# A change to a kernel

A Trainium2 kernel in Tile. Each change is traced through the code before it is run; then its result is given, and at the end why.

## The inputs

From the reference program:

~~~python
D_MODEL = 1024
BATCH = 1
SEQ = 2048
DEPTH = 1
N_META = 16
D_MIX = D_MODEL
GLA_HEADS = 4
GLA_DK = D_MIX // 4 // GLA_HEADS
GLA_DV = D_MIX // 2 // GLA_HEADS
GLA_RANK = 16
GLA_TAU = 16.0
GLA_CHUNK = 64
GLA_PAD = GLA_CHUNK - N_META
SWA_HEADS = 8
SWA_KV_HEADS = 2
SWA_GROUP = SWA_HEADS // SWA_KV_HEADS
SWA_HD = D_MIX // 2 // SWA_HEADS
SWA_WINDOW = 128
SWA_BLOCK = 128
ROPE_DIM = SWA_HD // 4
ROPE_THETA = 500000.0
D_FF = 4 * D_MODEL
EPS = 1e-5
IN_SIZES = (GLA_HEADS * GLA_DK,
            GLA_HEADS * GLA_DK,
            GLA_HEADS * GLA_DV,
            GLA_HEADS * GLA_DV,
            GLA_RANK,
            SWA_HEADS * SWA_HD,
            SWA_KV_HEADS * SWA_HD,
            SWA_KV_HEADS * SWA_HD)
D_IN = sum(IN_SIZES)
kernel_name = "hybrid_gla_swa_sink_meta_layer"
_drawn_inputs = setup_inputs
def setup_inputs(seed: int = 0) -> dict:
    key = jax.random.key(seed)
    ks = jax.random.split(key, 14)
    f32 = jnp.float32
    nrm = lambda k, shape, s: jax.random.normal(k, shape, f32) * s
    return {
        "x": nrm(ks[0], (BATCH, SEQ, D_MODEL), 1.0),
        "meta_tokens": nrm(ks[1], (N_META, D_MODEL), 1.0),
        "norm_mix_w": 1.0 + nrm(ks[2], (DEPTH, D_MODEL), 0.02),
        "w_in": nrm(ks[3], (DEPTH, D_MODEL, D_IN), D_MODEL ** -0.5),
        "w_gate_up": nrm(ks[4], (DEPTH, GLA_RANK, GLA_HEADS * GLA_DK), GLA_RANK ** -0.5),
        "b_gate": nrm(ks[5], (DEPTH, GLA_HEADS * GLA_DK), 0.1),
        "gla_norm_w": 1.0 + nrm(ks[6], (DEPTH, GLA_DV), 0.02),
        "sinks": nrm(ks[7], (DEPTH, SWA_HEADS), 1.0),
        "w_out": nrm(ks[8], (DEPTH, D_MIX, D_MODEL), D_MIX ** -0.5),
        "norm_ff_w": 1.0 + nrm(ks[9], (DEPTH, D_MODEL), 0.02),
        "w_ff1": nrm(ks[10], (DEPTH, D_MODEL, D_FF), D_MODEL ** -0.5),
        "w_ff2": nrm(ks[11], (DEPTH, D_FF, D_MODEL), D_FF ** -0.5),
        "final_norm_w": 1.0 + nrm(ks[12], (D_MODEL,), 0.02),
    }
def setup_inputs(seed=0):
    import zlib
    import numpy as np
    out = dict(_drawn_inputs(seed))
    spreads = {}
    factors = {'norm_mix_w': 3.112,
     'b_gate': 2.82,
     'gla_norm_w': 6.356,
     'sinks': 64.0,
     'norm_ff_w': 10.108,
     'final_norm_w': 8.265}
    for name, (base, spread) in spreads.items():
        noise = np.random.default_rng([zlib.crc32(name.encode()), seed]).standard_normal(out[name].shape)
        drawn = base * np.exp(spread * noise) if base else spread * noise
        out[name] = __import__('jax').numpy.asarray(drawn.astype(out[name].dtype))
    for name, factor in factors.items():
        out[name] = (out[name] * factor).astype(out[name].dtype)
    return out
~~~

## The kernel

This version passes the check below. Parts that the changes do not touch are left out, as marked.

~~~python
# ... lines 1 to 4 stand in the diff
from concourse import mybir
F32 = mybir.dt.float32
F32R = mybir.dt.float32r
U8 = mybir.dt.uint8
U32 = mybir.dt.uint32
AF = mybir.ActivationFunctionType
ALU = mybir.AluOpType
PSUM = bass.MemoryType.PSUM
DRAM = bass.MemoryType.DRAM
P = 128
D = 1024
L = 2048
KT = 8
NM = 16
NB = 512
TB = L // NB
# ... lines 21 to 24 left out
VH = 328
LEVELS = (64, 32, 16, 8, 4, 2, 1)
JOINT = 24
PLAIN = 32 - JOINT
GROUPS = [list(range(0, 8))] + ([list(range(8, PLAIN))] if PLAIN > 8 else [])
HALF_WAY = 3
# ... lines 31 to 36 stand in the diff
    def __init__(self, tc, a, out):
        self.tc, self.nc, self.a, self.out = tc, tc.nc, a, out
    def consts(self, cp):
# ... lines 40 to 42 left out
        self.nmix, self.nff, self.nfin = t[:, 0:8], t[:, 8:16], t[:, 16:24]
        self.sinks, self.hsel, self.gn, self.hmask = t[:, 24:32], t[:, 32:34], t[:, 34:35], t[:, 35:39]
        self.ones = cp.tile([P, P], F32, name="ones", tag="ones")
        nc.vector.memset(self.ones, 1.0)
# ... lines 47 to 50 left out
        ps = self.px.tile([P, NB], F32, name="warm", tag="sx")
        for _ in range(n):
# ... lines 53 to 74 left out
    def sumsq_add(self, src, acc, kt, n=NB, parts=P, fast=False):
        nc = self.nc
        if kt == 0:
            nc.scalar.activation(acc, src, AF.Square)
            return
        s = self.np_.tile([P, NB], F32, name="sq", tag="sq", bufs=3)[:parts, :n]
        nc.scalar.activation(s, src, AF.Square)
        (nc.vector if fast else nc.gpsimd).tensor_tensor(acc, acc, s, ALU.add)
    def rstd_bc(self, acc, n=NB, last=None):
        nc = self.nc
        ps = self.px.tile([P, NB], F32, name="psn", tag="sx")[:, :n]
        nc.tensor.matmul(ps, lhsT=self.ones, rhs=acc, start=True, stop=last is None)
        if last is not None:
            nc.tensor.matmul(ps, lhsT=self.ones, rhs=last, start=False, stop=True)
        return self.rsqrt_of(ps, n)
    def rsqrt_of(self, ps, n=NB):
        rb = self.np_.tile([P, NB], F32, name="rb", tag="rb", bufs=3)[:, :n]
        self.normed = self.rsqrt(self.np_, ps, n, 1.0 / D, rb), self.exped
        return rb
# ... lines 94 to 96 left out
        ps = self.px.tile([P, NB], F32, name="psn", tag="sx")[:n, :m]
        for j, acc in enumerate(accs):
            nc.tensor.matmul(ps[:, j : j + 1], lhsT=acc, rhs=self.ones[:, :1], start=True, stop=True)
        self.rsqrt(self.np_, ps, m, 1.0 / D, out, parts=n)
    def split_w(self, src, n=1024, key=None):
        nc, wp = self.nc, self.wp
        raw = wp.tile([P, 1024], F32, name="raw", tag="raw")[:, :n]
# ... lines 104 to 107 left out
        wh = wp.tile([P, 1024], F32R, name="wh", tag="wh")[:, :n]
        wl = wp.tile([P, 1024], F32R, name="wl", tag="wl")[:, :n]
# ... lines 110 to 112 left out
        if key not in self.low_at:
            nc.vector.tensor_tensor(wl, raw, wh.bitcast(F32), ALU.subtract)
            if key:
                at = self.low_at[key] = len(self.low_at)
                nc.sync.dma_start(out=self.lows[at, :, :n], in_=wl.bitcast(F32))
        return wh, wl
    def unit(self, name, dt=F32R, pool=None):
        pool = pool or self.ap_
        return pool.tile([P, 1024], dt, name=name, tag=pool.name)
# ... lines 122 to 124 left out
    def halves(self, name, dt, keep=None):
        rest = []
        def half():
            if not rest:
                t = self.unit(name, dt)
                if keep is not None:
                    keep.append(t)
                rest.extend((t[:, :NB], t[:, NB:]))
            return rest.pop(0)
        return half
# ... lines 135 to 139 left out
    def mm3(self, ps, wh, wl, ah, al, first, last, skip=False):
        nc = self.nc
        nc.tensor.matmul(ps, lhsT=wh, rhs=ah, start=first, stop=False, skip_group_check=skip)
        nc.tensor.matmul(ps, lhsT=wl, rhs=ah, start=False, stop=False, skip_group_check=skip)
        nc.tensor.matmul(ps, lhsT=wh, rhs=al, start=False, stop=last, skip_group_check=skip)
    def product(self, w, act, nk=KT, k0=0, n=NB, pool=None):
        wh, wl = w
        pool, tag = pool or (self.pd, "d")
        ps = pool.tile([P, NB], F32, name="psd", tag=tag)[:, :n]
# ... lines 149 to 154 left out
    def meta_prep(self, cp):
# ... lines 156 to 170 left out
        for kt in range(KT // 2):
            t = self.mp.tile([P, 48], F32R, name=f"umd{kt}", tag=f"umd{kt}")
            nc.vector.tensor_scalar(t, self.ones[:, :48], 0.0, None, ALU.mult)
            lo, d = xm[:, KT + kt, :], xm[:, 2 * KT + kt, :]
# ... lines 175 to 193 left out
    def in_prep(self, blk, between=()):
        nc, a = self.nc, self.a
        acc = self.np_.tile([P, NB], F32, name="acc", tag="acc", bufs=2)
# ... lines 197 to 211 left out
        ps = self.pd.tile([P, NB], F32, name="psd", tag="d")[:, :48]
# ... lines 213 to 224 left out
        st = sp.tile([P, NB], F32, name="st", tag="st", bufs=3)
# ... lines 226 to 246 left out
            pt = self.px.tile([P, NB], F32, name="psn", tag="sx")
# ... lines 248 to 254 left out
        u, accs, rb, ws, xs = [[], []], [], [], [], {}
# ... lines 256 to 264 left out
            t = wp.tile([P, 768], F32, name="raw", tag="w0", bufs=4)
# ... lines 266 to 269 left out
            h = wp.tile([P, 768], F32R, name="wh", tag="h0", bufs=5)[:, :n]
            l = wp.tile([P, 768], F32R, name="wl", tag="l0", bufs=5)[:, :n]
# ... lines 272 to 283 left out
                accs.append(self.np_.tile([P, NB], F32, name="acc", tag="acc", bufs=2))
# ... lines 285 to 289 left out
        raw = {}
# ... lines 291 to 297 left out
        raw[1, 1] = load_w(2, 4)
# ... lines 299 to 303 left out
        raw[1] = raw[1, 1]
# ... lines 305 to 342 left out
    def in_proj(self, hf, sp, pools=None):
        nc, a = self.nc, self.a
        u, rb, accs, cs = [], [], [], []
# ... lines 346 to 390 left out
                    st = sp.tile([P, NB], F32, name="st", tag="st", bufs=3)[:, :VH]
# ... lines 392 to 396 left out
        first, last = range(F_Q, F_Q + 3), range(NFEAT - 3, NFEAT)
# ... lines 398 to 495 left out
        for _ in cover:
            pass
        later = [lambda f=f, v=v: f(v) for f in (rest(7, "12"), fourth, rest(5, "11")) for v in range(2)]
# ... lines 499 to 516 left out
        wh, wl = (self.wp.tile([P, 1024], F32R, name=n, tag=n)[:, : 2 * VH] for n in ("wh", "wl"))
# ... lines 518 to 586 left out
        def store(tok, ch, ps, other=None):
            st = sp.tile([P, NB], F32, name="st", tag="st", bufs=3)[:, :VH]
            if other is None:
                nc.scalar.activation(st, ps, AF.Copy, scale=rt[:, tok : tok + 1])
            else:
                STT(st, ps, rt[:, tok : tok + 1], other, ALU.mult, ALU.add)
            nc.sync.dma_start(out=self.vals[tok, :, ch * VH : (ch + 1) * VH], in_=st)
        order = [(p, i) for p in (1, 2, 6, 7, 4, 5, 3) for i in range(2)]
        at = 2
        def ahead(n):
            nonlocal at
            while at < min(n, len(order)):
                prepare(*order[at])
                at += 1
# ... lines 601 to 604 left out
        one, two, three = {}, {}, {}
# ... lines 606 to 663 left out
        wh = self.wp.tile([P, 1024], F32R, name="wh", tag="wh")
        wl = self.wp.tile([P, 1024], F32R, name="wl", tag="wl")
# ... lines 666 to 680 left out
        lo, up = slice(0, NB), slice(NB, 1024)
# ... lines 682 to 773 left out
        lo, up = slice(0, 64), slice(64, P)
# ... lines 775 to 780 left out
        h1 = kr[up, 2, cols].bitcast(F32)
# ... lines 782 to 792 left out
        blk, j = b // 4, b % 4
# ... lines 794 to 804 left out
        lo, up = slice(0, 64), slice(64, P)
# ... lines 806 to 828 left out
        for _ in range(START):
# ... lines 830 to 885 left out
        st = sp.tile([P, 8, 4], F32, name="sst", tag="sst", bufs=2)
# ... lines 887 to 895 left out
        hs = slice(4 * kv, 4 * kv + 4)
# ... lines 897 to 954 left out
        lo, up = slice(0, 64), slice(64, P)
# ... lines 956 to 986 left out
        ps = self.pd.tile([P, NB], F32, name="lr", tag="d")
# ... lines 988 to 995 left out
        ps = self.gpsum("z")
# ... lines 997 to 1004 left out
        at, n = 0, 512
# ... lines 1006 to 1025 left out
        ps = self.gpsum("kT")
# ... lines 1027 to 1033 left out
        ps = self.gpsum("kv")
# ... lines 1035 to 1049 left out
        wh = gp.tile([P, 256], F32R, name="wgh", tag="kT", bufs=1)
# ... lines 1051 to 1054 left out
        front, last = self.gla_front(gp, self.gla_gates(0, gp)), L // 256 - 1
# ... lines 1056 to 1071 left out
        for _ in gates:
# ... lines 1073 to 1099 left out
        for _ in outs:
# ... lines 1101 to 1115 left out
        for _ in gates:
# ... lines 1117 to 1125 left out
        ps = self.gpsum("lv")
# ... lines 1127 to 1172 left out
        ps = self.pd.tile([P, NB], F32, name="dg", tag="d")
# ... lines 1174 to 1223 left out
    def gla_out(self, b, gp, AT, qB, kT, v, eB):
# ... lines 1225 to 1232 left out
        st = gp.tile([P, 2, 4], F32, name="gst", tag="gst")
# ... lines 1234 to 1247 left out
        ps = self.outer(kT, v, P)
# ... lines 1249 to 1259 left out
        rf = r.rearrange("p a b -> p (a b)")
# ... lines 1261 to 1272 left out
    def load_mix(self, blks, mx, pool=None):
        nc = self.nc
        for i, blk in enumerate(blks):
# ... lines 1276 to 1278 left out
                t = self.wp.tile([P, 1024], F32, name="mx", tag="raw")
# ... lines 1280 to 1288 left out
    def start_mix(self, blks, pool=None):
        mx = []
        return self.load_mix(blks, mx, pool), mx
    def out_proj(self, blk, mx, halloc, acc, after=None, ws=()):
        nc, a = self.nc, self.a
        hs = []
        for m in range(KT):
            w = ws[m] if m < len(ws) else self.split_w(a["wo"][m].rearrange("p k c -> p (k c)"), key=("wo", m))
            h = halloc()
            nc.sync.dma_start(out=h, in_=a["x"][blk, :, m, :])
            ps = yield from self.product(w, lambda k: mx[k])
            nc.vector.tensor_tensor(h, h, ps, ALU.add)
            self.sumsq_add(h, acc, m, fast=True)
            hs.append(h)
            if after:
                after(m, h)
            yield
        return hs
    def acc_tile(self):
        return self.np_.tile([P, NB], F32, name="acc", tag="acc", bufs=2)
    def trunk(self, blk, ahead_of, hid_unit, last):
        nc, a = self.nc, self.a
        ahead, mx = self.ahead or self.start_mix([blk])
        for _ in ahead:
            pass
        self.ahead = None
        acc = self.acc_tile()
        units = []
        def keep(m, h):
            nc.sync.dma_start(out=self.hmid[blk, :, m, :], in_=h)
        hs = yield from self.out_proj(blk, mx[0], self.halves("h", F32, units), acc, keep)
        f = []
        for m in range(KT):
            f.append(self.pair("f"))
# ... lines 1323 to 1336 stand in the diff
                self.rms.append(rb[0])
            r = self.np_.tile([P, NB], F32, name="fr", tag="sq", bufs=3)
            nc.vector.scalar_tensor_tensor(r, ps, 0.0, rb[0], ALU.max, ALU.mult)
            nc.scalar.activation(r, r, AF.Square)
            t = hid_unit(ff)
            h, l = t[:, :NB], t[:, NB:]
            nc.scalar.activation(h, r, AF.Copy)
            nc.vector.tensor_tensor(l, r, h.bitcast(F32), ALU.subtract)
            if last and ff in groups[0]:
                nc.sync.dma_start(out=self.held[ff], in_=t.bitcast(F32))
# ... lines 1347 to 1359 stand in the diff
            for m in range(KT):
                w = self.split_w(lambda t: self.w2_load(t, group, m), len(group) * P, ("w2", g, m))
                ps = yield from self.product(w, lambda k: hid[group[k]], len(group))
                nc.vector.tensor_tensor(hs[m], hs[m], ps, ALU.add)
                if g == len(groups) - 1:
                    if m % 2:
                        nc.sync.dma_start(out=self.hpart[blk, :, m - 1 : m + 1, :], in_=two(units[m // 2]))
                    if not last and m >= 2:
# ... lines 1368 to 1375 stand in the diff
        for g, group in enumerate(groups):
            until = group[-1] + 2 if g < len(groups) - 1 else group[-1] + 1
            while done < until:
                yield from up(done)
# ... lines 1380 to 1402 stand in the diff
        wl = self.wp.tile([P, 1024], F32R, name="wl", tag="wl")
        nc.scalar.activation(wh, src, AF.Copy)
        return (wh, wl), lambda: nc.vector.tensor_tensor(wl, src, wh.bitcast(F32), ALU.subtract)
    def w2_load(self, t, group, m):
        at = 0
        while at < len(group):
            k = group[at] % 8
            n = min(8 - k, len(group) - at)
            src = self.a["w2"][group[at] // 8, m, :, k : k + n, :].rearrange("p k c -> p (k c)")
# ... lines 1412 to 1429 stand in the diff
            self.nc.sync.dma_start(out=u.bitcast(F32), in_=self.held[len(hid)])
            hid.append((u[:, :NB], u[:, NB:]))
    def normed_tile(self, t, u, rb):
        for k in range(2):
            h = t[:, k * NB : (k + 1) * NB]
            m = 2 * u + k
            self.nc.vector.scalar_tensor_tensor(h, h, self.nff[:, m : m + 1], rb, ALU.mult, ALU.mult)
    def stage(self, blks, ax, hb, pq, spots):
        nc = self.nc
        ops = {n: [] for n in range(1, 8)}
        hu = [[], []]
        st = dict(blks=blks, ax=ax, hb=hb, pq=pq, ops=ops, hu=hu, rb=[])
        def op_hi(n, src):
            h, l = self.unit("oh", F32R, spots[n].pop(0)), self.unit("ol", F32R, spots[n].pop(0))
            nc.scalar.activation(h, src, AF.Copy)
            for c in (slice(0, NB), slice(NB, 1024)):
                ops[n].append((h[:, c], l[:, c]))
            return lambda: nc.vector.tensor_tensor(l, src, h.bitcast(F32), ALU.subtract)
        def normed(j, u):
            self.normed_tile(hu[j][u], u, st["rb"][j])
# ... lines 1450 to 1509 stand in the diff
            self.w2_load(raw, GROUPS[0], m)
        else:
            self.nc.sync.dma_start(out=raw, in_=self.a["wo"][m].rearrange("p k c -> p (k c)"))
    def cov_low(self, st, m):
        wl = st.setdefault("cov_wl", {})[m] = self.wp.tile([P, 1024], F32R, name="wl", tag="wl")
        if m > 1:
            at = self.low_at[("w2", 0, m) if st["tail"] else ("wo", m)]
            self.nc.sync.dma_start(out=wl.bitcast(F32), in_=self.lows[at])
        return wl
    def cov_split(self, st, m):
        nc = self.nc
        wh = self.wp.tile([P, 1024], F32R, name="wh", tag="wh")
        wl = st.get("cov_wl", {}).pop(m, None) or self.cov_low(st, m)
        st["cov_wl"].pop(m, None)
        raw = st["cov_raw"].pop(m)
        nc.scalar.activation(wh, raw, AF.Copy)
# ... lines 1526 to 1572 stand in the diff
        nc, a = self.nc, self.a
        tail, blks, ax, hb, pq = (st[n] for n in ("tail", "blks", "ax", "hb", "pq"))
        hu, rb, ops, op_hi, normed = (st[n] for n in ("hu", "rb", "ops", "op_hi", "normed"))
# ... lines 1576 to 1581 stand in the diff
        def raw_tile(name):
            return self.wp.tile([P, 1024], F32, name=name, tag="raw")
        def w_load(j, i):
# ... lines 1585 to 1588 left out
        def hi_a(j):
            w, W[j]["lo_a"] = w_hi(W[j]["r0"])
# ... lines 1591 to 1612 left out
        lows = {}
        def hi(n, u, src):
            lows[n, u] = op_hi(n, src)
        b11, b21, b12, b22 = hu[0][:2], hu[0][2:], hu[1][:2], hu[1][2:]
        t1 = [None, None]
# ... lines 1618 to 1620 left out
        def sum_2(u):
            TT(b11[u], b22[u], t1[u], ALU.subtract)
            hi(6, u, b11[u])
        def sum_3(u):
            TT(b12[u], b22[u], b12[u], ALU.subtract)
        def sum_4(u):
            TT(b21[u], b21[u], b11[u], ALU.subtract)
        add_up = lambda: (sums(0), sum_d(0))
        now = 0
        chain = [
            (1.23, 0, lambda: sum_1(0)),
            (1.23, 0, lambda: sum_2(0)),
            (1.23, 0, lambda: sum_1(1)),
# ... lines 1634 to 1647 stand in the diff
            (0, 0, lambda: hi_b(0)),
            (1.23, 6, lambda: W[0]["lo_b"]()),
            (0, 0, lambda: hi(7, 0, b12[0]), 16),
            (0, 0, lambda: hi(7, 1, b12[1])),
            (0, 0, lambda: hi_c(0)),
            (1.23, 7, lambda: lows[7, 0]()),
            (1.23, 5, lambda: W[0]["lo_c"]()),
            (1.23, 7, lambda: lows[7, 1]()),
            (0, 0, lambda: hi_d(0), 17),
            (0, 0, lambda: hi(4, 0, b21[0])),
            (0.69, 8, lambda: W[0]["lo_d"]()),
            (0, 0, lambda: hi(4, 1, b21[1]), 18),
            (1.23, 4, lambda: lows[4, 0]()),
            (1.23, 4, lambda: lows[4, 1]()),
            (0, 0, lambda: hi(3, 0, b22[0]), 19),
            (0, 0, lambda: hi(3, 1, b22[1])),
# ... lines 1664 to 1677 stand in the diff
            budget += us
            while chain and budget >= chain[0][0] and (len(chain[0]) < 4 or now >= chain[0][3]):
                cost, _, fn = chain.pop(0)[:3]
                budget -= cost
                fn()
# ... lines 1683 to 1698 stand in the diff
            if i % 2 == 0:
                if i // 2 + 1 < 8:
                    self.cov_split(st, i // 2 + 1)
                if i // 2 + 2 < 8 and i // 2 + 2 not in st["cov_raw"]:
# ... lines 1703 to 1752 stand in the diff
                c = slice(k * P, (k + 1) * P)
                self.mm3(ps, wh[:, c], wl[:, c], h, l, first and k == 0, k == 3, True)
        def relu2(x):
            nc.scalar.activation(x, x, AF.Relu)
            nc.scalar.activation(x, x, AF.Square)
        def bank(i):
            pool, tag = ((self.pd, "d"), (pq, "q"))[i]
# ... lines 1760 to 1775 left out
        def close_2(o):
            TT(o["u2"], o["c11"], o["t5"], ALU.add)
            o["t4"], _ = self.pair("t4", F32)
            TT(o["t4"], o["s"], o["u2"], ALU.subtract)
        if tail:
            W2 = Second(self, ax, hb, pq, ((0, 1, 2, 3), (4, 5, 6)), 0, 0, hops, (self.hres[0], self.hres[1]))
            W2.add_last()
# ... lines 1783 to 1790 stand in the diff
            mids = old is not None and old["j"] < full
            for slot, (n, b) in enumerate(((1, "b0"), (6, "b1"), (2, "b0"), (5, "b2"), (7, "b1"), (4, "b3"), (3, "b2"))):
                if n in (5, 4):
                    o[b] = bank(n == 4)
                todo = plan[min(j, 1)][slot] if nxt else ""
# ... lines 1796 to 1798 left out
                if mids and slot == 2:
                    to_ops(old, ((0, "c00"), (1, "s"), (2, "c11")))
                if mids and slot == 3:
# ... lines 1802 to 1855 left out
                if slot == 5:
# ... lines 1857 to 1859 left out
                if "c" in todo:
                    hi_c(j + 1)
# ... lines 1862 to 1869 stand in the diff
        close_0(old)
        W2.prepare_lo(1)
        while later:
            later.pop(0)()
        if not tail:
            to_ops(old, ((1, "s"), (2, "c11")))
            W2.job(0, lambda: (close_1(old), to_ops(old, ((4, "t5"), (6, "t3")))), front=True)
# ... lines 1877 to 1886 stand in the diff
    def last_down(self, blks, hs, units, hid, ws, rest, pq):
        nc = self.nc
        pools = ((self.pd, "d"), (pq, "q"))
        def final(nb, c, acc, sq=None):
            n = c.stop - c.start
            rf = self.rstd_bc(acc[:, c], n, sq)
            yield
            for m in (0, 1, 4, 5):
                h = units[nb][m % 2][m // 4].rearrange("p (two c) -> p two c", two=2)[:, :, c]
                o = self.unit("o", F32).rearrange("p (k c) -> p k c", k=1024 // n)[:, :2, :]
                nc.vector.tensor_tensor(o, h, rf.unsqueeze(1).to_broadcast([P, 2, n]), ALU.mult)
# ... lines 1898 to 1900 left out
        for nb, c in [(0, slice(0, NB)), (1, slice(0, 256)), (1, slice(256, NB))]:
            n = c.stop - c.start
            tail = nb == 1 and c.stop == NB
# ... lines 1904 to 1939 left out
        for _ in todo:
            pass
    def drive(self, dense, until=lambda: False):
        for _ in dense:
            self.mix_stage()
            if until():
                return
    def mix_stage(self):
        for s in list(self.streams):
            if next(s, self) is self:
# ... lines 1950 to 1953 left out
    def run(self):
        tc, nc = self.tc, self.nc
        nc.scalar.preload_act_table_set("natural_log_exp_and_others")
# ... lines 1957 to 1963 stand in the diff
        self.half_way = False
        with (
            tc.tile_pool(name="scratch", bufs=1, space=DRAM) as dr,
            tc.tile_pool(name="const", bufs=1) as cp,
            tc.tile_pool(name="norm", bufs=1) as self.np_,
            tc.tile_pool(name="wts", bufs=3) as self.wp,
            tc.tile_pool(name="acts", bufs=16) as self.ap_,
            contextlib.ExitStack() as rest,
            tc.tile_pool(name="pd", bufs=3, space=PSUM) as self.pd,
            tc.tile_pool(name="px", bufs=2, space=PSUM) as self.px,
        ):
            self.feat = dr.tile([TB, P, NFEAT, NB], F32, name="feat", tag="feat")
            self.vals = dr.tile([L // P, P, VC], F32, name="vals", tag="vals")
            self.mix = dr.tile([TB, P, KT, NB], F32, name="mix", tag="mix")
            self.hres = dr.tile([2, P, KT, NB], F32, name="hres", tag="hres")
            self.hops = dr.tile([7, 7, P, 2, NB], F32, name="hops", tag="hops")
            self.hops_j = dr.tile([JOINT // 4, 7, P, 2, NB], F32, name="hops_j", tag="hops_j")
            self.hmid = dr.tile([2, P, KT, NB], F32, name="hmid", tag="hmid")
            self.hpart = dr.tile([2, P, KT, NB], F32, name="hpart", tag="hpart")
# ... lines 1983 to 1989 stand in the diff
            sa = left.enter_context(tc.tile_pool(name="sa", bufs=1, side="right"))
            metas = contextlib.ExitStack()
            self.mp = metas.enter_context(tc.tile_pool(name="mp", bufs=1, side="right"))
            with (
                tc.tile_pool(name="w0", bufs=1) as w0,
                tc.tile_pool(name="pe", bufs=3, space=PSUM) as pe,
# ... lines 1996 to 1998 left out
            with (
                tc.tile_pool(name="tw", bufs=16) as self.tw,
                tc.tile_pool(name="vw", bufs=1) as self.vw,
                tc.tile_pool(name="pe", bufs=3, space=PSUM) as self.pe,
# ... lines 2003 to 2006 left out
            with (
                tc.tile_pool(name="pm", bufs=1, space=PSUM) as self.pm,
                tc.tile_pool(name="mixc", bufs=1) as mc,
                tc.tile_pool(name="swa", bufs=1) as sp,
                tc.tile_pool(name="gla", bufs=1) as gp,
            ):
# ... lines 2013 to 2023 left out
                hb = self.hb = rest.enter_context(tc.tile_pool(name="hb", bufs=5, side="right"))
                hid_unit = lambda ff: self.unit("hid", F32R, hb if ff % 9 < 5 else self.ap_)
                self.drive(self.trunk(0, lambda: self.start_mix([1]), hid_unit, False))
                last = self.trunk(1, None, lambda ff: self.unit("hid", F32R), True)
                self.drive(last, lambda: self.half_way)
                self.need_mix(16)
            with (
                tc.tile_pool(name="ax", bufs=16) as ax,
                tc.tile_pool(name="pq", bufs=3, space=PSUM) as pq,
            ):
# ... lines 2034 to 2040 stand in the diff
        (0, 0, False, "c21", ALU.add),
        (3, 3, False, "c21", ALU.add),
# ... lines 2043 to 2048 left out
    def __init__(self, lay, ax, hb, pq, groups, flip, k0, hops, srcs):
        self.lay, self.nc, self.a, self.ax, self.hb, self.pq = lay, lay.nc, lay.a, ax, hb, pq
        self.w_hi, self.k0, self.hops, self.srcs = lay.w_hi, k0 // 2, hops, srcs
# ... lines 2052 to 2054 left out
        for pairs in groups:
# ... lines 2056 to 2067 left out
        self.R, self.B, self.w, self.b, self.acc, self.low = {}, {}, {}, {}, {}, {}
# ... lines 2069 to 2083 left out
        for s in range(2, len(self.steps)):
            self.job(s - self.AHEAD, self.prepare, s)
        for u in range(2):
            self.job(3 * n, self.sum_acc, "f", "e", "f", u)
            self.job(3 * n + 1, self.sum_acc, "e", "e", "x", u)
        self.hid, self.ws, self.raw = [None] * 4, [None] * 8, {}
    def add_last(self):
        for k, at in enumerate((34, 36, 39, 40)):
            self.job(at - 4, self.load_hid, k)
            self.job(at, self.split_hid, k)
# ... lines 2094 to 2117 stand in the diff
    def load_r(self, kp, quad):
        t = self.R[kp, quad] = self.lay.unit("rw", F32, self.ax)
        k = 2 * (self.k0 + kp)
        src = self.a["w2q"][k : k + 2, :, quad * NB : (quad + 1) * NB]
        self.nc.sync.dma_start(out=two(t), in_=src.rearrange("k p c -> p k c"))
    def load_b(self, s):
        st = self.steps[s]
        t = self.B[s] = self.lay.unit("b", F32)
        self.nc.sync.dma_start(out=two(t), in_=self.hops[st["kp"], st["op"]])
    def load_acc(self, name, j, odd, pool=None):
        self.acc[name] = []
# ... lines 2129 to 2146 left out
        self.hid[k] = self.split(self.raw["h", k])
# ... lines 2148 to 2158 left out
    def sum_4(self, kp):
        self.combine(kp, 1, 1, 0, ALU.subtract)
# ... lines 2161 to 2163 left out
        st = self.steps[s]
# ... lines 2165 to 2176 left out
    def before(self, slot):
        if slot % 2 == 0:
            self.do(slot // 2)
        if slot == -4:
            self.prepare_hi(0)
        elif slot == -2:
            self.prepare_lo(0)
            self.prepare_hi(1)
    def do(self, at):
        for fn in self.jobs.pop(at, ()):
            fn()
    def run(self):
        lay, nc = self.lay, self.nc
        pools = ((lay.pd, "d"), (self.pq, "q"))
# ... lines 2191 to 2196 left out
        for s, st in enumerate(self.steps):
# ... lines 2198 to 2212 left out
        acc = self.acc
        tiles = {n: [acc[n][m // 2][:, (m % 2) * NB : (m % 2 + 1) * NB] for m in range(4)] for n in ("c11", "c21", "e", "f")}
        hs = [[None] * KT for _ in range(2)]
# ... lines 2216 to 2218 left out
        rest = [lambda: evict(*read)]
# ... lines 2220 to 2274 left out
    hs = np.zeros((P, 2), np.float32)
# ... lines 2276 to 2293 left out
~~~

## The check

Each version is built for the chip and then run in the instruction-level simulator with its race detector on. The run must end, and the outputs must be finite and agree with the reference within bounds. A version can fail by a data race, a semaphore race, a deadlock, NaN or inf, wrong values, a read of memory that it has not written, or a refusal by the build. The simulator fills memory that was never written with NaN and refuses most reads of bytes that still belong to an earlier tile. Tile gives a tile its slot at its first write; tiles of one tag take their slots in the order in which the code first writes them, while other ready work may be reordered; a deadlock over slots is found when the kernel is built.

## Change 1, to the kernel above

~~~diff
--- before.py
+++ after.py
@@ -1,4 +1,5 @@
 import contextlib
+import itertools
 import numpy as np
 import concourse.bass as bass
 import concourse.tile as tile
@@ -31,6 +32,8 @@
 F_SK, F_SQ, F_Q, F_K, F_R = 0, 1, 5, 7, 9
 NFEAT = 13
 START, PACE = 9, 9
+HU = ((12, 9), (10, 7), (7, 4), (5, 2))
+HELD = ((3, (1, 1, 0)), (2, (1, 1, 0)), (1, (1, 0)))[:]
 def two(t):
     return t.rearrange("p (k c) -> p k c", k=2)
 class Layer:
@@ -1323,14 +1326,14 @@
             self.split_scaled(hs[m], self.nff[:, m : m + 1], f[m])
         rb = []
         hid = {}
-        early = self.early_steps = self.early()
+        early = self.early() if last else None
         ws = []
         def weights(ff):
             return self.split_w(a["w1"][ff].rearrange("p k c -> p (k c)"), key=("w1", ff))
         def up(ff):
             w = ws.pop() if ws else weights(ff)
             ps = yield from self.product(w, lambda k: f[k])
-            if last and HALF_WAY - 2 < ff < PLAIN - 1:
+            if last and 0 < ff < PLAIN - 1:
                 ws.append(weights(ff + 1))
             if not rb:
                 rb.append(self.rstd_bc(acc))
@@ -1347,13 +1350,8 @@
             else:
                 hid[ff] = h, l
             if last:
-                self.half_way = ff >= HALF_WAY
-                if ff <= HALF_WAY:
+                for _ in range(8 // PLAIN):
                     next(early, None)
-                    next(early, None)
-                else:
-                    for _ in range(3):
-                        next(self.prefetch, None)
             yield
         def down(g):
             group = groups[g]
@@ -1368,8 +1366,6 @@
                         self.ahead = self.ahead or ahead_of()
                         for _ in range(2 if len(group) < 8 else 3):
                             next(self.ahead[0], None)
-                if last:
-                    next(self.prefetch, None)
                 yield
         groups = GROUPS
         done = 0
@@ -1380,23 +1376,10 @@
                 done += 1
             if g or not last:
                 yield from down(g)
-    def outputs(self, blk, tiles):
-        nc = self.nc
-        acc = self.acc_tile()
-        for m in range(KT):
-            self.sumsq_add(tiles[m], acc, m, fast=True)
-            if m % 2:
-                yield
-        rf = self.rstd_bc(acc)
-        yield
-        for m in range(KT + 1):
-            if m < KT:
-                h = tiles[m]
-                nc.vector.scalar_tensor_tensor(h, h, self.nfin[:, m : m + 1], rf, ALU.mult, ALU.mult)
-            if m:
-                nc.sync.dma_start(out=self.out[blk, :, m - 1, :], in_=tiles[m - 1])
-            if m % 2 == 0:
-                yield
+        if last:
+            for _ in early:
+                pass
+            yield from self.third()
     def w_hi(self, src):
         nc = self.nc
         wh = self.wp.tile([P, 1024], F32R, name="wh", tag="wh")
@@ -1412,18 +1395,33 @@
             self.nc.sync.dma_start(out=t[:, at * P : (at + n) * P], in_=src)
             at += n
     def early(self):
-        nc = self.nc
-        self.hu0, (self.mix2, self.mx2) = [], self.start_mix([2], lambda k: self.hb if k < 5 else self.ap_)
-        for u in range(4):
-            t = self.unit("hu", F32)
-            nc.sync.dma_start(out=two(t), in_=self.hmid[0, :, 2 * u : 2 * u + 2, :])
-            self.hu0.append(t)
-        yield
-        for u in range(6):
-            next(self.mix2)
-            if u < 4:
-                self.normed_tile(self.hu0[u], u, self.rms[0])
-            yield
+        mix, self.mx2 = self.start_mix([2], lambda k: self.hb if k < 5 else self.ap_)
+        yield from mix
+    def third(self):
+        nc = self.nc
+        self.hu = [[], []]
+        def before():
+            for blk in range(2):
+                for u in range(4):
+                    t = self.unit("hu", F32)
+                    nc.sync.dma_start(out=two(t), in_=self.hmid[blk, :, 2 * u : 2 * u + 2, :])
+                    self.hu[blk].append(t)
+                yield
+            for blk in range(2):
+                for u in range(4):
+                    self.normed_tile(self.hu[blk][u], u, self.rms[blk])
+                    if u % 2:
+                        yield
+        self.prefetch = before()
+        units = []
+        def after(m, h):
+            if m % 2:
+                nc.sync.dma_start(out=self.hres[0, :, m - 1 : m + 1, :], in_=two(units[m // 2]))
+            self.half_way = m >= HALF_WAY
+            for _ in range(2):
+                next(self.prefetch, None)
+        self.acc2 = self.acc_tile()
+        yield from self.out_proj(2, self.mx2[0], self.halves("h", F32, units), self.acc2, after)
     def held_units(self, hid, pools):
         for pool in pools:
             u = self.unit("hid", F32R, pool)
@@ -1450,60 +1448,34 @@
         st.update(op_hi=op_hi, normed=normed)
         return st
     def joint_pair(self, blks, ax, hb, pq):
-        nc, a = self.nc, self.a
-        spots = {1: [ax] * 4, 2: [ax] * 4, 6: [ax] * 4, 5: [None] * 4, 7: [hb] * 4, 4: [hb, ax, None, None], 3: [ax] + [None] * 3}
+        spots = {
+            1: [hb] * 4, 2: [ax] * 4, 6: [ax] * 4, 5: [None] * 4, 7: [ax] * 4,
+            4: [hb, ax, None, None], 3: [ax] + [None] * 3,
+        }
         st = self.stage(blks, ax, hb, pq, spots)
         st.update(tail=False, rb=self.rms, t1=[None, None])
-        for _ in self.early_steps:
-            pass
-        st["mx"], mix = self.mx2, self.mix2
-        hu = st["hu"]
-        hu[0] += self.hu0
-        self.hu0 = None
-        def load():
-            for u in range(4):
-                t = self.unit("hu", F32, ax)
-                nc.gpsimd.dma_start(out=two(t), in_=self.hmid[blks[1], :, 2 * u : 2 * u + 2, :])
-                hu[1].append(t)
-        def norm(u):
-            st["normed"](1, u)
-            st["normed"](1, u + 1)
-        def op(n, u):
-            st["op_hi"](n, hu[0][u])()
-            st["op_hi"](n, hu[0][u + 1])()
-        def prefetch():
-            load()
-            for _ in range(3):
-                next(mix, None)
-                yield
-            op(1, 0)
-            next(mix, None)
-            yield
-            norm(0)
-            yield
-            norm(2)
-            yield
-            op(2, 2)
-            yield
-            for _ in mix:
-                yield
-        self.prefetch = prefetch()
+        for j in range(2):
+            st["hu"][j] += self.hu[j]
+        self.hu = None
+        mix, st["mx"] = self.start_mix([3], ax)
+        self.prefetch = itertools.chain(self.prefetch, mix)
         return st
     def joint_run(self, st):
-        nc = self.nc
+        for _ in self.prefetch:
+            pass
         for m in range(3):
             self.cov_load(st, m)
         self.cov_split(st, 0)
-        for _ in self.prefetch:
-            pass
-        st["hid"], st["units"], st["acc"] = st["mx"][0], [], self.acc_tile()
-        for u in range(4):
-            t = self.unit("h", F32)
-            nc.sync.dma_start(out=two(t), in_=self.a["x"][2, :, 2 * u : 2 * u + 2, :])
-            st["units"].append(t)
-        st["hs"] = [st["units"][m // 2][:, (m % 2) * NB : (m % 2 + 1) * NB] for m in range(KT)]
+        st["hid"], st["units"], st["acc"], st["hs"] = st["mx"][0], [], self.acc_tile(), []
+        for u in range(2):
+            self.cov_unit(st, u)
         with self.tc.manual_schedule():
             self.ordered(st)
+    def cov_unit(self, st, u):
+        t = self.unit("h", F32)
+        self.nc.sync.dma_start(out=two(t), in_=self.a["x"][3, :, 2 * u : 2 * u + 2, :])
+        st["units"].append(t)
+        st["hs"] += [t[:, :NB], t[:, NB:]]
     def cov_load(self, st, m):
         raw = st.setdefault("cov_raw", {})[m] = self.wp.tile([P, 1024], F32, name="raw", tag="raw")
         if st["tail"]:
@@ -1526,47 +1498,16 @@
         if m < 2:
             nc.vector.tensor_tensor(wl, raw, wh.bitcast(F32), ALU.subtract)
         st.setdefault("cov_w", {})[m] = wh, wl
-    def tail_pair(self, blks, ax, hb, pq):
-        nc, a = self.nc, self.a
-        spots = {1: [ax] * 4, 2: [ax] * 4, 6: [ax] * 4, 5: [ax] * 3 + [None], 7: [hb] * 4, 4: [hb] + [None] * 3, 3: [None] * 4}
+    def tail_stage(self, blks, ax, hb, pq):
+        spots = {
+            1: [hb] * 4, 2: [ax] * 3 + [None], 6: [None] * 4, 5: [ax, ax, None, None], 7: [ax] * 4,
+            4: [ax] * 4, 3: [hb, ax, ax, None],
+        }
         st = self.stage(blks, ax, hb, pq, spots)
-        st.update(tail=True, t1=[ax, ax], hs=self.left[0], rb=[self.rb2], hid=[])
-        ahead, mx = self.ahead
-        self.ahead = None
-        acc = st["acc"] = self.acc_tile()
-        hu, normed, op_hi = st["hu"], st["normed"], st["op_hi"]
-        for u in range(4):
-            t = self.unit("hu", F32)
-            nc.sync.dma_start(out=two(t), in_=self.hres[0, :, 2 * u : 2 * u + 2, :])
-            hu[0].append(t)
-        done = []
-        def store(m, h):
-            nc.sync.dma_start(out=self.hres[1, :, m, :], in_=h)
-        def after(m, h):
-            done.append((m, h))
-            if m:
-                store(*done[m - 1])
-            for _ in range((2, 2, 0, 2, 1, 1, 1, 1)[m]):
-                next(self.finish, None)
-            if m in (4, 5):
-                normed(0, 2 * m - 8)
-                normed(0, 2 * m - 7)
-            if m in (6, 7):
-                op_hi(m - 5, hu[0][2 * m - 12])()
-                op_hi(m - 5, hu[0][2 * m - 11])()
-            if m == 3:
-                self.held_units(st["hid"], [hb] * 5)
-            if m == 7:
-                self.cov_load(st, 0)
-                self.cov_load(st, 1)
-                self.held_units(st["hid"], [None] * 3)
-                store(m, h)
-        for _ in ahead:
-            pass
-        yield from self.out_proj(blks[1], mx[0], self.halves("h", F32, hu[1]), acc, after, self.left[1])
-        for _ in self.finish:
-            pass
-        self.cov_split(st, 0)
+        st.update(tail=True, t1=[None, None], hid=[])
+        return st
+    def tail_pair(self, st):
+        st["hs"] = self.left[0]
         with self.tc.manual_schedule():
             self.ordered(st)
     def ordered(self, st):
@@ -1576,6 +1517,8 @@
         hs1, hid3, w_hi = st["hs"], st["hid"], self.w_hi
         nj, j0, full = (16, 0, 14) if tail else (JOINT // 2, PLAIN // 2, JOINT // 2)
         hops = self.hops if tail else self.hops_j
+        nk = len(GROUPS[0]) if tail else KT
+        rest = self.rest if tail else []
         lo_half, up_half = slice(0, NB), slice(NB, 1024)
         TT = nc.vector.tensor_tensor
         W = {}
@@ -1634,14 +1577,14 @@
             (1.23, 0, lambda: sum_2(1)),
             (1.23, 6, lambda: lows[6, 0]()),
             (1.23, 6, lambda: lows[6, 1]()),
+            (1.23, 0, lambda: sum_4(0)),
+            (1.23, 0, lambda: sum_4(1)),
             (0, 0, lambda: hi(5, 0, t1[0])),
             (1.23, 0, lambda: sum_3(0)),
             (1.23, 5, lambda: lows[5, 0]()),
             (0, 0, lambda: hi(5, 1, t1[1])),
             (1.23, 0, lambda: sum_3(1)),
             (1.23, 5, lambda: lows[5, 1]()),
-            (1.23, 0, lambda: sum_4(0)),
-            (1.23, 0, lambda: sum_4(1)),
             (0, 0, lambda: hi_a(0), 10),
             (1.23, 1, lambda: W[0]["lo_a"]()),
             (2.8, 0, add_up, 12),
@@ -1664,14 +1607,16 @@
             (1.23, 3, lambda: lows[3, 0]()),
             (1.23, 3, lambda: lows[3, 1]()),
         ]
-        if tail:
-            chain[:0] = [
-                (3.0, 0, lambda: rb.append(self.rsqrt_of(psn))),
-                (1.38, 0, lambda: normed(1, 0)),
-                (1.38, 0, lambda: normed(1, 1)),
-                (1.38, 0, lambda: normed(1, 2)),
-                (1.38, 0, lambda: normed(1, 3)),
-            ]
+        chain[:0] = [
+            (0, 0, lambda: hi(1, 0, b11[0])),
+            (0, 0, lambda: hi(1, 1, b11[1])),
+            (1.23, 1, lambda: lows[1, 0]()),
+            (0, 0, lambda: hi(2, 0, b21[0])),
+            (1.23, 1, lambda: lows[1, 1]()),
+            (0, 0, lambda: hi(2, 1, b21[1])),
+            (1.23, 2, lambda: lows[2, 0]()),
+            (1.23, 2, lambda: lows[2, 1]()),
+        ]
         budget = 0.0
         def work(us):
             nonlocal budget
@@ -1683,16 +1628,16 @@
         def need(n):
             while any(c[1] == n for c in chain):
                 work(max(chain[0][0] - budget, 0))
-        psn, adds = None, None
+        adds = None
         def cov_add(m, ps):
             TT(hs1[m], hs1[m], ps, ALU.add)
             if tail:
-                nc.sync.dma_start(out=self.hone[m // 2, :, m % 2, :], in_=hs1[m])
+                nc.sync.dma_start(out=self.hone[1, m // 2, :, m % 2, :], in_=hs1[m])
                 return
             if 0 < m < KT - 1:
                 self.sumsq_add(hs1[m - 1], st["acc"], m - 1, fast=True)
             if m % 2:
-                nc.sync.dma_start(out=self.hres[0, :, m - 1 : m + 1, :], in_=two(st["units"][m // 2]))
+                nc.sync.dma_start(out=self.hres[1, :, m - 1 : m + 1, :], in_=two(st["units"][m // 2]))
         for i in range(16):
             m, half = i // 2, i % 2
             now = i
@@ -1703,50 +1648,54 @@
                     self.cov_load(st, i // 2 + 2)
             if i in (6, 11):
                 w_load(0, int(i == 11))
+            if not tail and i in (3, 7):
+                self.cov_unit(st, (i + 1) // 4 + 1)
             if half == 0:
                 ps = self.pd.tile([P, NB], F32, name="psd", tag="d")
             wh, wl = st["cov_w"][m]
-            for k in range(4 * half, 4 * half + 4):
+            for k in range(nk // 2 * half, nk // 2 * (half + 1)):
                 c = slice(k * P, (k + 1) * P)
-                self.mm3(ps, wh[:, c], wl[:, c], *hid3[k], k == 0, k == 7)
-            if i == 1 and tail:
-                psn = self.px.tile([P, NB], F32, name="psn", tag="sx")
-                nc.tensor.matmul(psn, lhsT=self.ones, rhs=st["acc"], start=True, stop=True)
+                self.mm3(ps, wh[:, c], wl[:, c], *hid3[k], k == 0, k == nk - 1)
             if adds:
                 cov_add(*adds)
             adds = (m, ps) if half else None
             if i >= (2 if tail else 0):
                 work(2.72 - ((0.69 if tail else 1.38) if half == 0 else 0))
+            if tail and i < 2:
+                for _ in range(6):
+                    if rest:
+                        rest.pop(0)()
         cov_add(*adds)
         now = 16
         if not tail:
             budget = 0.0
-        f_acc, f_state = None, {}
-        def f_load(u):
-            t = f_state[u] = self.unit("h1", F32)
-            nc.sync.dma_start(out=two(t), in_=self.hone[u])
-        def f_square(u, i):
-            nonlocal f_acc
-            if f_acc is None:
-                f_acc = self.acc_tile()
-            self.sumsq_add(f_state[u][:, i * NB : (i + 1) * NB], f_acc, 2 * u + i, fast=True)
-        def f_norm():
-            f_state["rf"] = self.rstd_bc(f_acc)
-        def f_scale(u, i):
-            h = f_state[u][:, i * NB : (i + 1) * NB]
+        f_acc, f_state = [None, None], {}
+        def f_load(b, u):
+            t = f_state[b, u] = self.unit("h1", F32)
+            nc.sync.dma_start(out=two(t), in_=self.hone[b, u])
+        def f_square(b, u, i):
+            if f_acc[b] is None:
+                f_acc[b] = self.acc_tile()
+            self.sumsq_add(f_state[b, u][:, i * NB : (i + 1) * NB], f_acc[b], 2 * u + i, fast=True)
+        def f_norm(b):
+            f_state["rf", b] = self.rstd_bc(f_acc[b])
+        def f_scale(b, u, i):
+            h = f_state[b, u][:, i * NB : (i + 1) * NB]
             m = 2 * u + i
-            nc.vector.scalar_tensor_tensor(h, h, self.nfin[:, m : m + 1], f_state["rf"], ALU.mult, ALU.mult)
+            nc.vector.scalar_tensor_tensor(h, h, self.nfin[:, m : m + 1], f_state["rf", b], ALU.mult, ALU.mult)
             if i:
-                nc.sync.dma_start(out=self.out[1, :, m - 1 : m + 1, :], in_=two(f_state[u]))
+                nc.sync.dma_start(out=self.out[b, :, m - 1 : m + 1, :], in_=two(f_state[b, u]))
         later = []
         if not tail:
-            later.append(lambda: setattr(self, "rb2", self.rstd_bc(st["acc"])))
-        for of in (f_square, f_scale) if tail else ():
-            for u in range(4):
-                later += [lambda u=u: f_load(u), lambda: None, lambda: None]
-                later += [lambda u=u, i=i, of=of: of(u, i) for i in range(2)]
-            if of is f_square:
-                later += [lambda: None, f_norm]
+            later.append(lambda: st2["rb"].append(self.rstd_bc(self.acc2)))
+            later.append(lambda: st2["rb"].append(self.rstd_bc(st["acc"])))
+        for b in range(2) if tail else ():
+            for of in (f_square, f_scale):
+                for u in range(4):
+                    later += [lambda b=b, u=u: f_load(b, u), lambda: None, lambda: None]
+                    later += [lambda b=b, u=u, i=i, of=of: of(b, u, i) for i in range(2)]
+                if of is f_square:
+                    later += [lambda: None, lambda b=b: f_norm(b)]
         def pair_product(ps, w, n, first):
             wh, wl = w
             for k, (h, l) in enumerate(ops[n]):
@@ -1783,8 +1732,10 @@
         else:
             pairs = tuple(range(nj // 2))
             part = self.hpart[0], self.hmid[1]
-            W2 = Second(self, ax, hb, pq, (pairs[:3], pairs[3:]), 1, PLAIN // 2, hops, (part[0], part[1]))
-            W2.add_mix(st)
+            n = 3 + len(pairs) % 2
+            W2 = Second(self, ax, hb, pq, (pairs[:n], pairs[n:]), 1, PLAIN // 2, hops, (part[0], part[1]))
+            st2 = self.tail_st = self.tail_stage([2, 3], ax, hb, pq)
+            W2.add_tail(st2)
         for j in range(nj):
             o = {"j": j, "b0": bank(0), "b1": bank(1)}
             nxt = j < nj - 1
@@ -1862,8 +1813,10 @@
                     sum_d(j + 1)
                 if slot == 6:
                     relu2(o["s"])
-                if j >= 2 and slot in (3, 6, 0) and later:
-                    later.pop(0)()
+                if j >= 2 and slot in (3, 6, 0):
+                    for _ in range(2):
+                        if later:
+                            later.pop(0)()
                 if j >= nj - 2:
                     W2.before(7 * (j - nj) + slot)
             old = o
@@ -1877,10 +1830,11 @@
             W2.job(1, lambda: (close_2(old), to_ops(old, ((5, "u2"), (3, "t4")))), front=True)
         hs, units, hid, ws, rest = W2.run()
         if not tail:
-            for fn in rest:
-                fn()
-            self.finish = self.outputs(blks[0], hs[0])
-            self.left = hs[1], W2.wo
+            self.rest = rest
+            rest.pop(0)()
+            for m in range(KT):
+                rest.append(lambda m=m: nc.sync.dma_start(out=self.hone[0, m // 2, :, m % 2, :], in_=hs[0][m]))
+            self.left = (hs[1],)
             return
         for _ in self.last_down(blks, hs, units, hid, ws, rest, pq):
             pass
@@ -1957,7 +1911,6 @@
         self.have_v = self.have_s = self.have_r = 0
         self.done_s = self.done_g = 0
         self.ahead = None
-        self.finish = None
         self.left = None
         self.rms = []
         self.low_at = {}
@@ -1983,7 +1936,7 @@
             self.lows = dr.tile([4 + KT + PLAIN + KT * len(GROUPS), P, 1024], F32, name="lows", tag="lows")
             self.held = dr.tile([8, P, 1024], F32, name="held", tag="held")
             self.hlast = dr.tile([4, P, 2, NB], F32, name="hlast", tag="hlast")
-            self.hone = dr.tile([4, P, 2, NB], F32, name="hone", tag="hone")
+            self.hone = dr.tile([2, 4, P, 2, NB], F32, name="hone", tag="hone")
             self.consts(cp)
             self.warm_up()
             left = contextlib.ExitStack()
@@ -2034,7 +1987,7 @@
                 st = self.joint_pair([0, 1], ax, hb, pq)
                 self.drive(last)
                 self.joint_run(st)
-                self.drive(self.tail_pair([2, 3], ax, hb, pq))
+                self.tail_pair(self.tail_st)
 class Second:
     AHEAD = 2
     ORDER = (
@@ -2094,24 +2047,23 @@
         for mp, at in enumerate((42, 44, 45, 47)):
             self.job(at - 5, self.load_w, mp)
             self.job(at, self.split_ws, mp)
-    def add_mix(self, st):
+    def add_tail(self, st):
         lay, end = self.lay, len(self.steps)
-        lay.ahead = lay.start_mix([3], self.ax)
-        self.wo = []
-        def ahead():
-            next(lay.ahead[0], None)
-        for i in range(4):
-            self.job(end - 10 + 2 * i, ahead)
-            self.job(end - 8 + 2 * i, ahead)
-        def wo_load():
-            self.raw["wo"] = lay.wp.tile([P, 1024], F32, name="raw", tag="raw")
-            self.nc.sync.dma_start(out=self.raw["wo"], in_=self.a["wo"][0].rearrange("p k c -> p (k c)"))
-        def wo_split():
-            w, lo = lay.w_hi(self.raw["wo"])
-            lo()
-            self.wo.append(w)
-        self.job(end - 6, wo_load)
-        self.job(end - 1, wo_split)
+        def load(j, u):
+            t = lay.unit("hu", F32, self.ax)
+            self.nc.sync.dma_start(out=two(t), in_=lay.hres[j, :, 2 * u : 2 * u + 2, :])
+            st["hu"][j].append(t)
+        def norm(j, u):
+            st["normed"](j, u)
+        for i, (at, then) in enumerate(HU):
+            for u in range(2):
+                self.job(end - at, load, i // 2, 2 * (i % 2) + u)
+                self.job(end - then + u, norm, i // 2, 2 * (i % 2) + u)
+        for at, pools in HELD:
+            self.job(end - at, lay.held_units, st["hid"], [self.ax if p else None for p in pools])
+        self.job(end - 3, lay.cov_load, st, 0)
+        self.job(end - 2, lay.cov_load, st, 1)
+        self.job(end - 1, lay.cov_split, st, 0)
     def job(self, at, fn, *args, front=False):
         jobs = self.jobs.setdefault(at, [])
         jobs.insert(0 if front else len(jobs), lambda: fn(*args))
~~~

### Trace

1. Hunks in order.
- Imports `itertools`; adds constants `HU`, `HELD`.
- `trunk`: `early` only when `last`; `ws` prefetch from ff=1; `early` stepped `8 // PLAIN` = 1 per ff; `outputs` removed; ends with `self.third()`.
- `early` loads only mix block 2 (`hb` for k<5, `acts` otherwise); new `third` runs `out_proj(2)`, writes `hres[0]`, makes `acc2`, loads `hu[0]`, `hu[1]` from `hmid` into `acts`.
- `joint_pair`: new `spots`, mix block 3 into `ax`; `joint_run`/`cov_unit` load `x[3]`.
- `tail_stage`, `tail_pair` replace the old generator.
- `ordered`: `nk`, `rest`, `sum_4` moved, `hi(1)`/`hi(2)` prefixed to `chain`, `hone[1]`, `hres[1]`, final norm for two blocks, `st2["rb"]`, `add_tail`, two `later` pops per slot.
- `hone` grows to `[2, 4, P, 2, NB]` in DRAM.
- `add_tail`: `hres` loads into `ax`, `held_units`, `cov_load`, `cov_split`.

2. Constants. `PLAIN` = 8, `GROUPS` = [0..7], so `nk` = 8 in both passes, the old k ranges 0-3 and 4-7, stop at k=7. Joint `nj` = 12, `pairs` has 6, `n = 3 + 0` = 3: unchanged. For the last block `g or not last` is false, so `down` never runs, as before. `ws`: ff=1..6 append weights(ff+1), popped at ff=2..7; balanced.

3. When does `drive(last, lambda: self.half_way)` stop, and does `self.hu` exist then? `half_way` is now set only in `third.after`, true at m=3; the `yield` after `after` returns it. `after(0)` takes two `next`s: the loads of `hu[0]` and `hu[1]`, four units each. `after(1)` norms block 0 (yields at u=1, 3), `after(2)` block 1. By m=3 both lists hold four normed units, so `st["hu"][j] += self.hu[j]` copies complete lists. `self.hu = None` is harmless: `before()` is exhausted at `after(3)`. `rms[0]`, `rms[1]` were appended in `up(0)` of each trunk.

4. Is mix block 2 or 3 read before it is written? `start_mix([2])` now runs from ff=0, `start_mix([3], ax)` after `need_mix(16)`. The guard inside `load_mix` (lines 1276-1278) is left out. The old code also began block 2 before `need_mix(16)`, at ff=0. Block 3 is consumed by `after(4..7)`, which looks up the reassigned `self.prefetch`: 8 steps, the remainder drained in `joint_run`.

5. Do `rb` slots cycle (`tag="rb", bufs=3`)? Printed order: `rms[0]`, `rms[1]`, `rstd_bc(acc2)`, `rstd_bc(st["acc"])`, two `rf`, then `last_down`. The fourth reuses `rms[0]`'s slot, whose readers (`normed_tile` at m=1, block-0 `up`) are long traced. The joint chain no longer calls `normed`. The `rf` tiles follow readers in `add_tail.norm`, which lie in the joint pass. No cycle.

6. Do `acc` slots cycle (`bufs=2`)? Order: trunk 0, trunk 1, `acc2`, `st["acc"]`, `f_acc[0]`, `f_acc[1]`. `acc2` needs trunk 0's released: yes. `st["acc"]`, first written at `cov_add` m=1, takes trunk 1's, read at ff=0. `acc2` and `st["acc"]` are both read at j=2, slot 0 (two pops). `f_acc[0]`, `f_acc[1]` come after. `later` fires inside the j loop, after `st2 = self.tail_st = ...`, so the name is bound, and `rb[0]` is block 2, `rb[1]` block 3, matching `hres[0]`, `hres[1]`. `cov_add` squares m-1 = 0..5 only; tiles 6 and 7 lie in left-out lines, with this condition unchanged.

7. `cov_unit` timing. Units 0, 1 give hs 0..3. i=3: u = 4//4+1 = 2; i=7: u = 8//4+1 = 3. `cov_add(m)` runs at i = 2m+2: m=4 at i=10, m=6 at i=14, m=7 after the loop. Every `hs1[m]` is loaded first. `hres[1]` pairs are written at m=1,3,5,7, before `add_tail.load` in `W2.run`; `hres[0]` pairs come from `third.after` at the same m.

8. Does the prefix chain keep in-place arithmetic right? `hi(1,u,b11[u])` with its low, and `hi(2,u,b21[u])` with its low, precede `sum_2` (`b11 = b22 - t1`) and `sum_4` (`b21 -= b11`); the chain pops strictly in order, so splits read the original blocks. Old `op(1,0)` split `hu[0][0..1]` = b11, `op(2,2)` `hu[0][2..3]` = b21: same operands. `sum_4` still follows `sum_2`; `hi(5)` and `sum_3` touch `t1`, `b12`, `b22`, so crossing them changes nothing. In the tail both blocks arrive normed: HU loads at end-12, -10, -7, -5, norms at end-9/-8, -7/-6, -4/-3, -2/-1; each norm trails its load, and list order is u=0..3. `spots` give four entries per op, two calls of two.

9. `hone[0]` and `rest`. `W2.run` returns `rest = [evict...]` plus left-out entries. One is popped at once, eight stores appended, and the tail pops 6+6 = 12 at i=0, 1, before the first `cov_add` at i=2 touches `hs1`. The length of `rest` is built in lines 2220 onward, left out; the pops cover it if at most five entries exist originally. Order keeps evictions before stores. `f_load(0,u)` runs at j≥2 and `hone[1]` is complete after the cover loop. `later` has 2×(20+2+20) = 84 entries; pops from j=2..15 are 14×3×2 = 84. Exact, with `while later` behind it.

10. `held_units`: HELD gives 3+3+2 = 8 units, `held[0..7]`, written in `up` for ff in `groups[0]`. The old `wo` preload and `psn` are gone together with their readers. `cov_split(st,0)` with m=0 computes `wl` itself.

11. Slot deadlock in `acts` (16), `hb` (5), `ax` (16)? In `third`: mix 2 holds 3 `acts` and 5 `hb`, `hu` 8, `h` up to 4: 15 of 16 once trunk-1 `h`, `f`, `hid` tiles are released, whose readers are all traced before. Joint cover, `ax`: mix 3 8 + op 2 4 + op 6 4 = 16; op 7 is gated to `now >= 16`, after the cover matmuls release mix 3, then 4+1+1 more fit. `hb`: op 1 4 + op 4 1 = 5, mix 2 released by `out_proj`. `acts`: hu 8 + h 4 + op 5 4 = 16, with `t1`'s allocation (lines 1618-1620) left out; `b21` is freed only at `hi(4)`. The `h` units release after their `hres[1]` stores. Tail start, `ax`: hu 8 + held 5 = 13, + op 2 3 = 16; op 5 needs two more, freed from held after cover reads or `hu`; `hi(5)` on ScalarE could block later `cov_split` copies if no slot frees. The W2 accumulator pools and the `t1` lines, which decide this, are left out.

12. Weighing. Data flow, indices and arithmetic order close on printed lines; Tile orders the SBUF, PSUM and DRAM tile accesses. The slot counts land on exactly 16, 16 and 5, with no excess shown; a build-time deadlock is the main residual risk, an undrained `rest` the second. The riskiest new read is `f_load(0,u)` of `hone[0]`, closed by `if tail and i < 2: for _ in range(6): ... rest.pop(0)()`. The forecast is a pass.

Verdict before the run: it passes the check (chance of passing: 57 in 100).

### Result

The version deadlocked.

~~~text
DeadlockException: Deadlock detected!
Tile ol_13688 (needed by I-13693, InstTensorTensor from kernel.py::1445) is waiting for a slot of tag 'ax' of pool 'ax' (bufs=16); all of that tag's slots are held by hu_13117, hu_13119, oh_13347, oh_13363, oh_13473, oh_13617, oh_13620, oh_13647, oh_13664, oh_13690, ol_13348, ol_13474, ol_13618, ol_13621, ol_13648, ol_13665.
If the tiles on a line above must be live at the same time, raise bufs= for their tag or give some of them another tag.
  line 2240, in kernel: with tile.TileContext(nc) as tc:
~~~

## Trying a fix

The message shows `ol_13688` waiting in the tail pass, because only `add_tail` puts `hu` tiles in `ax`. The new tail `spots` put 3 tiles of operand 2, 2 of 5, 4 of 7, 4 of 4 and 2 of 3 there. The first four make 13. `hi(3, 1, ...)` then writes `oh_13690`, the 14th. Both `b22` units, `hu_13117` and `hu_13119`, fill 16. `lows[3, 0]()` needs a 17th slot for `ol_13688`, yet only that subtraction ends the use of `b22[0]`. The products still need every operand. The change's `load` in `add_tail` and `3: [hb, ax, ax, None]` together set it off. One repair is to let the low half precede `oh_13690`. Swapping two chain entries does this without moving any tile. Operand 4 peaks at exactly 16 and needs no edit.

~~~diff
--- before.py
+++ after.py
@@ -1604,6 +1604,6 @@
             (1.23, 4, lambda: lows[4, 1]()),
             (0, 0, lambda: hi(3, 0, b22[0]), 19),
+            (1.23, 3, lambda: lows[3, 0]()),
             (0, 0, lambda: hi(3, 1, b22[1])),
-            (1.23, 3, lambda: lows[3, 0]()),
             (1.23, 3, lambda: lows[3, 1]()),
         ]
~~~

At `lows[3, 0]()` the tag now holds 13 operand tiles and two `hu` units, so `ol_13688` takes slot 16. `b22[0]` then frees a slot for the other high half. The joint pass shares the chain, and the swap only releases a unit of `acts` earlier there; `need(3)` still drains all entries. The remaining risk is a hidden fault: slots for `Second` at the tail's end, where `ax` operands free in another order, or the final norm's tiles. Chance of passing: 66 in 100.

The patched version passed the check.

The patched version passed the simulator's check; it was not run on a chip. The swap cures the fault and keeps every placement of the change. In the chain `hi(3, 1, b22[1])` now comes behind the 1.23 entry of `lows[3, 0]`. The forecast's "the swap only releases a unit of `acts` earlier there" is therefore too narrow, since the joint pass gets the later copy too. Slots for `Second` and the final norm caused no failure.

## Why change 1 failed

The rule is that a tile keeps its slot until its last use, read or write, so a subtract whose result waits for a slot cannot free its own source. It comes from the build's message and from `op_hi`, whose returned subtract reads `src` after the copy has. Before the change the tail's `hu` units lay in `acts`, so the 15 operand tiles in `ax` did not compete there with the `hu` units.

On a chip. The build stops while the instructions are being ordered, so no program exists and nothing reaches a chip.

The trace in hindsight. Step 11 counted the tail's `ax` use only at its start ("hu 8 + held 5 = 13, + op 2 3 = 16") and stopped at op 5. It never followed the chain to ops 7, 4 and 3. Its closing claim, "The W2 accumulator pools and the `t1` lines, which decide this, are left out", is wrong in "which decide this": the tiles in the message all come from printed lines, namely `spots` in `tail_stage`, `lay.unit("hu", F32, self.ax)` and the chain entries. Its "`b21` is freed only at `hi(4)`" is also wrong: the subtract that `op_hi` returns reads `src` again, so `lows[4, 0]` and `lows[4, 1]` are the last readers of `b21`. Step 5's "The joint chain no longer calls `normed`" is wrong in "no longer": the removed entries stood under `if tail:`, so only the tail's chain called it.

Step 12's "no excess shown" rested on that unfinished count. The second risk it named, an undrained `rest`, stands unchanged in the patched version and caused no failure in that check.

To carry over. When a change reassigns tiles among fixed-size pools, count the live tiles of each tag at every first write up to the last one, including source tiles whose last reader is the very instruction that waits for the slot.
